# A change to a kernel

A Trainium2 kernel in Tile. Each change is traced through the code before it is run; then its result is given, and at the end why.

## The inputs

From the reference program:

~~~python
D_MODEL = 1024
BATCH = 1
SEQ = 256
DEPTH = 4
N_MIXERS = 3
HEAD_DIM = 64
ROT_DIM = HEAD_DIM // 4
ROPE_THETA = 500000.0
NORM_EPS = 1e-6
D_FF = 4 * D_MODEL
DIFF_HEADS = D_MODEL // (2 * HEAD_DIM)
DIFF_QK_WIDTH = DIFF_HEADS * 2 * HEAD_DIM
DIFF_V_DIM = 2 * HEAD_DIM
DIFF_IN = 2 * DIFF_QK_WIDTH + DIFF_HEADS * DIFF_V_DIM
DENSE_Q_BLOCK = 128
MOBA_HEADS = D_MODEL // HEAD_DIM
MOBA_BLOCK = 256
MOBA_TOPK = 3
MOBA_Q_CHUNK = 32
MOBA_IN = 3 * MOBA_HEADS * HEAD_DIM
SWA_HEADS = D_MODEL // HEAD_DIM
SWA_KV_HEADS = SWA_HEADS // 8
SWA_WINDOW = 128
SWA_Q_BLOCK = SWA_WINDOW
SWA_IN = (SWA_HEADS + 2 * SWA_KV_HEADS) * HEAD_DIM
N_DIFF = (DEPTH + 2) // 3
N_MOBA = (DEPTH + 1) // 3
N_SWA = DEPTH // 3
kernel_name = "hybrid_diff_moba_swa_sink_trunk"
_drawn_inputs = setup_inputs
def setup_inputs(seed: int = 0) -> dict:
    key = jax.random.key(seed)
    ks = jax.random.split(key, 24)
    f32 = jnp.float32
    nrm = lambda k, shape, scale: jax.random.normal(k, shape, f32) * scale
    x = jax.random.normal(ks[0], (BATCH, SEQ, D_MODEL), f32)
    positions = jnp.broadcast_to(jnp.arange(SEQ, dtype=jnp.int32)[None, :], (BATCH, SEQ))
    return {
        "x": x,
        "positions": positions,
        "attn_norm_g": 1.0 + nrm(ks[1], (DEPTH, D_MODEL), 0.02),
        "mlp_norm_g": 1.0 + nrm(ks[2], (DEPTH, D_MODEL), 0.02),
        "diff_w_in": nrm(ks[3], (N_DIFF, D_MODEL, DIFF_IN), D_MODEL ** -0.5),
        "diff_w_out": nrm(ks[4], (N_DIFF, DIFF_HEADS * DIFF_V_DIM, D_MODEL), (DIFF_HEADS * DIFF_V_DIM) ** -0.5),
        "diff_lam_q1": nrm(ks[5], (N_DIFF, HEAD_DIM), 0.1),
        "diff_lam_k1": nrm(ks[6], (N_DIFF, HEAD_DIM), 0.1),
        "diff_lam_q2": nrm(ks[7], (N_DIFF, HEAD_DIM), 0.1),
        "diff_lam_k2": nrm(ks[8], (N_DIFF, HEAD_DIM), 0.1),
        "diff_subln_g": 1.0 + nrm(ks[9], (N_DIFF, DIFF_V_DIM), 0.02),
        "moba_w_in": nrm(ks[10], (N_MOBA, D_MODEL, MOBA_IN), D_MODEL ** -0.5),
        "moba_w_out": nrm(ks[11], (N_MOBA, MOBA_HEADS * HEAD_DIM, D_MODEL), (MOBA_HEADS * HEAD_DIM) ** -0.5),
        "swa_w_in": nrm(ks[12], (N_SWA, D_MODEL, SWA_IN), D_MODEL ** -0.5),
        "swa_b_in": nrm(ks[13], (N_SWA, SWA_IN), 0.02),
        "swa_sinks": nrm(ks[14], (N_SWA, SWA_HEADS), 0.5),
        "swa_w_out": nrm(ks[15], (N_SWA, SWA_HEADS * HEAD_DIM, D_MODEL), (SWA_HEADS * HEAD_DIM) ** -0.5),
        "mlp_w_up": nrm(ks[16], (DEPTH, D_MODEL, D_FF), D_MODEL ** -0.5),
        "mlp_w_down": nrm(ks[17], (DEPTH, D_FF, D_MODEL), 0.5 * D_FF ** -0.5),
        "final_norm_g": 1.0 + nrm(ks[18], (D_MODEL,), 0.02),
    }
def setup_inputs(seed=0):
    import zlib
    import numpy as np
    out = dict(_drawn_inputs(seed))
    spreads = {}
    factors = {'mlp_norm_g': 3.19,
     'diff_subln_g': 3.591,
     'swa_b_in': 24.706,
     'swa_sinks': 20.581,
     'final_norm_g': 8.299}
    for name, (base, spread) in spreads.items():
        noise = np.random.default_rng([zlib.crc32(name.encode()), seed]).standard_normal(out[name].shape)
        drawn = base * np.exp(spread * noise) if base else spread * noise
        out[name] = __import__('jax').numpy.asarray(drawn.astype(out[name].dtype))
    for name, factor in factors.items():
        out[name] = (out[name] * factor).astype(out[name].dtype)
    return out
~~~

## The kernel

This version passes the check below. Parts that the changes do not touch are left out, as marked.

~~~python
import math
from contextlib import ExitStack
import numpy as np
import concourse.bass as bass
import concourse.tile as tile
from concourse import bass_isa, mybir
from concourse._compat import with_exitstack
from concourse.masks import make_identity
F32 = mybir.dt.float32
F32R = mybir.dt.float32r
I32 = mybir.dt.int32
AF = mybir.ActivationFunctionType
OP = mybir.AluOpType
AX = mybir.AxisListType
P = 128
D = 1024
S = 256
NT = S // P
# ... lines 19 to 25 left out
RAW = 4
SPLIT = 3
# ... lines 28 to 40 left out
def f(ap):
    return ap.bitcast(F32)
class Task:
    def __init__(self, engine, cost, do, after, lag, rank, take, order, name):
        self.lag, self.rank, self.order, self.name, self.ways = lag, rank, order, name, {engine: (cost, do)}
        self.after, self.take, self.gives, self.done = [x for x in after if x is not None], take or {}, [], 0.0
def after(x, engine):
    return x.lag if x.engine != engine else OWN if engine in ("DVE", "ACT") else 0.0
class Plan:
    def __init__(self, room):
        self.tasks, self.room, self.now, self.named = [], room, None, 0
    def add(self, engine, cost, do, after=(), lag=None, rank=1, take=None, named=True):
        lag = {"PE": 0.2, "POOL": 0.08}.get(engine, 0.13) if lag is None else lag
        t = Task(engine, cost, do, after, lag, rank, take, len(self.tasks), self.named if named else None)
        self.tasks.append(t)
        self.named += named
        return t
    def give(self, name, tasks, holder, i=0):
        back = [name, holder, i, len(tasks)]
        for t in tasks:
            t.gives.append(back)
    def forth(self, key):
        tokens = {k: [(0.0, x) for x in ids] for k, ids in self.room.items()}
        waits, ready, free, given = [len(t.after) for t in self.tasks], {}, {}, {}
# ... lines 65 to 73 left out
        for _ in self.tasks:
# ... lines 75 to 117 left out
    def back(self, last):
        waits, ready, free, held = [len(t.before) for t in self.tasks], {}, {}, [0.0] * len(self.tasks)
# ... lines 120 to 122 left out
        for _ in self.tasks:
# ... lines 124 to 151 left out
        last, found = self.forth(self.first_key), []
        for _ in range(TRIES):
# ... lines 154 to 163 left out
        self.tc, self.engine = tc, engine
# ... lines 165 to 170 left out
def trunk(ctx: ExitStack, tc: tile.TileContext, xT, gains, lams, swa_row, fng, weights, out):
    nc = tc.nc
    V, A, G, T = (Ordered(tc, x) for x in (nc.vector, nc.scalar, nc.gpsimd, nc.tensor))
    cst = ctx.enter_context(tc.tile_pool(name="cst", bufs=1))
    tiny = ctx.enter_context(tc.tile_pool(name="tiny", bufs=2))
    sb = ctx.enter_context(tc.tile_pool(name="sb", bufs=2))
# ... lines 177 to 183 left out
        return sb.tile(shape, dt, tag=f"slot{j}", name=name, bufs=1)
    def r3(n):
        return lambda t: t.rearrange("p (a b) -> p a b", a=n)
    plan = Plan({"wk": range(4), "acc": range(2), "raw": range(RAW), "w": range(SPLIT), "e": (4, 5),
                 "et": (6, 7, 12, 13), "q": (2, 3), "o": range(2), "ns": range(2), "sq": range(2)})
    add, give = plan.add, plan.give
    def act(n, do, after=(), more=0.0, **kw):
        return add("ACT", 0.105 + 0.00083 * n + more, do, after, **kw)
    def dve(n, do, after=(), more=0.0, **kw):
        return add("DVE", 0.072 + 0.00104 * n + more, do, after, **kw)
    PSUM, SCALED, SUMMED = -0.04, 0.09, 0.19
    def either(costs, to_act, to_dve, after=(), **kw):
# ... lines 196 to 199 left out
        A.activation(o, x, AF.Copy, scale=scale)
    def on_dve(o, x, scale):
        V.tensor_scalar(o, x, scale, None, op0=OP.mult)
    def pe(cost, do, after=(), rank=1, **kw):
        return add("PE", cost, do, after, rank=rank, **kw)
    main = [None, 0.0]
    def product(cost, do, after, take=None, named=True):
        main[0] = t = pe(cost, do, [*after, main[0]], 2, take=take, named=named)
        main[1] += cost
        t.done = main[1]
        return t
# ... lines 211 to 218 left out
    class Piece:
        def __init__(self, i, parts=1, loads=None, cuts=(0, 1024, 2048), split=True):
            self.i, self.hi, self.lo = i, [], []
            self.cuts, self.tiles = cuts, {}
            load = loads or []
            for h in range(len(load), parts):
                load.append(add("DMA", 3.2 / parts, lambda h=h: self.load(h, parts), load[-1:], lag=2.0,
                                take={"raw": 1} if h == 0 else None, named=h == 0))
# ... lines 227 to 231 left out
        def split(self, got):
            self.hi, self.lo = [], []
            for h, (lo, hi) in enumerate(zip(self.cuts, self.cuts[1:])):
                a = act(hi - lo, lambda h=h: self.high(h), [got[h], *self.hi[-1:]], take={"w": 1} if h == 0 else None, rank=3)
                b = dve(hi - lo, lambda h=h: self.low(h), [a], rank=3)
                self.hi.append(a)
                self.lo.append(b)
        def load(self, h, parts):
            if h == 0:
                j = plan.now.got["raw"][0]
                self.tiles["raw"] = sb.tile([P, 2048], F32, tag=f"raw{j}", name=f"raw{self.i}", bufs=1)
            s = slice(2048 * h // parts, 2048 * (h + 1) // parts)
            nc.sync.dma_start(self.tiles["raw"][:, s], weights[self.i, :, s])
        def high(self, h):
            if h == 0:
                j = plan.now.got["w"][0]
                for t in ("whi", "wlo"):
                    self.tiles[t] = sb.tile([P, 2048], F32R, tag=f"{t}{j}", name=f"{t}{self.i}", bufs=1)
            s = slice(*self.cuts[h:h + 2])
            A.activation(self.tiles["whi"][:, s], self.tiles["raw"][:, s], AF.Copy)
        def low(self, h):
            s = slice(*self.cuts[h:h + 2])
            V.tensor_tensor(self.tiles["wlo"][:, s], self.tiles["raw"][:, s], f(self.tiles["whi"][:, s]), op=OP.subtract)
        def at(self, w, n, k):
            return r3(n)(self.tiles[("whi", "wlo")[w]])[:, k]
        def ready(self, w, n, k):
            last = (k + 1) * 2048 // n
            return (self.hi, self.lo)[w][sum(c < last for c in self.cuts[1:])]
    class Form(Piece):
        def __init__(self, of, got, number):
            self.i, self.cuts, self.tiles, self.of = number, of.cuts, {}, of
            self.split(got)
        def high(self, h):
            self.tiles["raw"] = self.of.tiles["raw"]
            super().high(h)
# ... lines 267 to 274 stand in the diff
        return pieces[-1]
    def release(x):
        give("w", [main[0]], x.hi[0])
# ... lines 278 to 298 left out
    minus_half = cst.tile([P, 2 * NT], F32, name="minus_half")
    V.memset(minus_half, -0.5)
    warm = bank("p_warm")
    for _ in range(WARM):
# ... lines 303 to 316 left out
    G.affine_select(out=band[:, 1, :], in_=band[:, 1, :], compare_op=OP.is_gt, fill=NEG, base=0,
                    pattern=[[1, P]], channel_multiplier=-1)
# ... lines 319 to 325 left out
        last = [add("GIVEN", 3.3, lambda: None, lag=0.0)]
        def tiny_op(do, more=0.05):
            last[:] = [dve(0, do, last, more, rank=4)]
        def small(do, more=0.0):
# ... lines 330 to 333 left out
        lo = cst.tile([P, NT, 8], F32, name="an_lo")
# ... lines 335 to 337 left out
        part = cst.tile([P, NT, 8], F32, name="turns_part")
        for turn, bits in ((2.0 ** 16 * math.pi, 10), (2.0 * math.pi, 9), (2.0 * math.pi, 20)):
            E, step = (G, small) if bits == 10 else (V, tiny_op)
            def less(x, c, E=E, step=step):
                if E is V:
                    step(lambda: V.scalar_tensor_tensor(x, q, -c, x, op0=OP.mult, op1=OP.add))
                else:
                    step(lambda: G.tensor_scalar(part, q, -c, None, op0=OP.mult))
                    step(lambda: G.tensor_tensor(x, x, part, op=OP.add))
# ... lines 347 to 372 left out
    def lambdas(after):
        lam_init = [0.8 - 0.6 * math.exp(-0.3 * i) for i in (0, 3)]
        st = {}
        def load():
# ... lines 377 to 383 left out
        def last():
            V.tensor_tensor(nlam, st["ls"][:, 1], st["ls"][:, 0], op=OP.subtract)
            for s in range(2):
                V.tensor_scalar(nlam[:, s:s + 1], nlam[:, s:s + 1], -lam_init[s], None, op0=OP.add)
                V.tensor_scalar(sg[:, s:s + 1], sg[:, s:s + 1], 1.0 - lam_init[s], None, op0=OP.mult)
        a = add("DMA", 0.8, load, [after], lag=6.5)
# ... lines 390 to 395 stand in the diff
            self.gain, self.both, self.acc = gain, [None] * 4, None
            self.x, self.r = (cst.tile([P, NT], F32, name=f"{x}{next(norms)}") for x in ("nx", "nr"))
            self.hi, self.lo, self.last = [None] * 8, [None] * 8, None
        def part(self, d, after, on_vector=False):
            j, b = d // 2, d % 2
            def high():
                if self.both[j] is None:
                    self.both[j] = sb.tile([P, 2, 2, S], F32R, tag=f"hg{j}", name=f"hg{j}", bufs=1)
                A.activation(self.both[j][:, b, 0], hT[j][:, S * b:S * b + S], AF.Copy, scale=self.gain[:, d:d + 1])
            def low():
                V.scalar_tensor_tensor(self.both[j][:, b, 1], hT[j][:, S * b:S * b + S], self.gain[:, d:d + 1],
                                       f(self.both[j][:, b, 0]), op0=OP.mult, op1=OP.subtract)
# ... lines 408 to 415 left out
        def sum(self, j, after, rank=1):
# ... lines 417 to 419 left out
                    self.acc = sb.tile([P, 512], F32, tag="acc2", name="acc2", bufs=1)
# ... lines 421 to 433 left out
        def row(self, rank=1):
            def do():
                self.s = sb.tile([P, S], F32, tag="rows", name="rows", bufs=1)
                G.partition_all_reduce(self.s, self.acc[:, :S], P, bass_isa.ReduceOp.add)
            held = add("DVE", 0.84, lambda: None, [self.last], lag=-0.84, rank=rank)
            return add("POOL", 1.95, do, [self.last, held], rank=rank)
        def column(self, rank=1):
            x = self.x
            def do():
                s = self.s.rearrange("p (t m) -> p t m", t=NT)
                V.tensor_tensor(s, s, ident[:, None, :].to_broadcast([P, NT, P]), op=OP.mult)
                V.tensor_reduce(x, s, axis=AX.X, op=OP.add)
                V.tensor_scalar(x, x, 1.0 / D, EPS, op0=OP.mult, op1=OP.add)
            return x, dve(512, do, [self.row(rank)], 0.48, rank=rank)
        def column_by_products(self):
            x = self.x
            st = {}
            def do():
                st["p"] = bank("p_sum")
                for t in range(NT):
                    matmul(st["p"][:, P * t:P * t + P], self.acc[:, P * t:P * t + P], ones, True, True)
            def done():
                V.tensor_scalar(x, st["p"][:, :S].rearrange("p (t m) -> p t m", m=P)[:, :, 0], 1.0 / D, EPS,
                                op0=OP.mult, op1=OP.add)
            a = pe(0.45, do, [self.last], take={"wk": 1})
            z = dve(2, done, [a], 0.08)
            give("wk", [z], a)
# ... lines 461 to 467 stand in the diff
        st, last = {}, []
        count = width // 256
        per = 8 // count
        for x in range(count):
            w = piece()
# ... lines 473 to 475 left out
    def projected(n, w, st, ks, width=512, order=PRODUCTS):
        per, done = 2048 // width, []
        for at, (t, k, a, b) in enumerate((t, k, a, b) for k in ks for a, b in order for t in range(NT)):
            def do(t=t, k=k, a=a, b=b):
                if not st:
                    st["p"] = two_banks("p_in")
                matmul(st["p"][:, t, :width], n.both[k // 2][:, k % 2, a, P * t:P * t + P], w.at(b, per, k % per),
                       k + a + b == 0, k == 7 and (a, b) == order[-1])
# ... lines 484 to 486 left out
    def first_two(n):
        made, st, done, order = [], ({}, {}), ([], []), PRODUCTS[::2] + PRODUCTS[1:2]
        def load(y, h, parts, last):
            return add("DMA", 3.4 / parts, lambda: made[y].load(h, parts), last, lag=2.0, take={"raw": 1} if h == 0 else None)
        loads, last = [[] for _ in range(4)], []
# ... lines 492 to 516 left out
        ta = sb.tile([P, NT, nsub, 16], F32, tag="ropea", name="ropea", bufs=1)
        tb = sb.tile([P, NT, nsub, 16], F32, tag="ropeb", name="ropeb", bufs=1)
# ... lines 519 to 527 left out
    def scores(q, k, both, mask, sinks, sums_of, after, begin=None):
        st = {}
# ... lines 530 to 571 left out
        st = {}
        def do():
            st["p"] = bank("p_t")
            for j in range(3):
                transpose(st["p"][:, P * j:P * j + P], e()[:, 1 + P * j:1 + P * j + P])
# ... lines 577 to 594 left out
        t.ways["POOL"] = 0.14 + 0.00234 * n, lambda: do(G.tensor_copy)
        return t
    def turn(src, n, after):
        st = {}
        def do():
            st["p"] = bank("p_qk")
            for b in range(n):
                for t in range(NT):
                    transpose(st["p"][:, S * b + P * t:S * b + P * t + P], src(b, t))
# ... lines 604 to 608 left out
            def high():
                j = plan.now.got["q"][0]
                self.high = sb.tile([P, 2, S], F32R, tag=f"u{j - 2}", name="qh", bufs=1)
                self.both = room(j, [P, 2, 2, S], "qhl", F32R)
                A.activation(self.high, p(), AF.Copy, scale=0.125)
            def low():
                if not both:
                    V.scalar_tensor_tensor(self.both[:, 0], p(), 0.125, f(self.high), op0=OP.mult, op1=OP.subtract)
                    return
                for h, s in enumerate(HALVES):
                    V.scalar_tensor_tensor(self.both[s, :, h], p()[s], 0.125, f(self.high[s]), op0=OP.mult, op1=OP.subtract)
# ... lines 620 to 629 left out
        def high():
            for h, s in enumerate(HALVES):
                A.activation(keys.tiles[0][s, :n, h, :], p()[s], AF.Copy)
        def low():
            for h, s in enumerate(HALVES):
                o = keys.tiles[1][HALVES[1 - h] if keys.both else s, :n, h, :]
                V.tensor_tensor(o, p()[s], f(keys.tiles[0][s, :n, h, :]), op=OP.subtract)
# ... lines 637 to 639 left out
        hi = add("ACT", 0.36 + 0.0017 * S * n, high, [a])
        lo = dve(2 * S * n, low, [hi], 0.3)
# ... lines 642 to 683 left out
                ss = st["ss"] = tiny.tile([P, 2 * NT], F32, tag="ss", name="ss")
# ... lines 685 to 691 left out
                V.scalar_tensor_tensor(st["ss"], st["ss"], 1.0 / P, el, op0=OP.mult, op1=OP.add)
# ... lines 693 to 704 left out
            def high():
                st["both"] = room(14 + g, [P, 2, 2, S], "oo", F32R)
                A.activation(st["both"][:, :, 0], r3(2)(st["q"]), AF.Copy, scale=gain)
            def low():
                V.scalar_tensor_tensor(st["both"][:, :, 1], r3(2)(st["q"]), gain, f(st["both"][:, :, 0]),
                                       op0=OP.mult, op1=OP.subtract)
# ... lines 711 to 725 left out
    class Heads:
# ... lines 727 to 757 left out
        def pair(self, g, v, shared, after):
            st = {}
            def values():
# ... lines 761 to 771 left out
            def high():
                st["both"] = room(14 + g, [P, 2, 2, S], "oo", F32R)
                A.activation(st["both"][:, :, 0], r3(2)(st["p"]), AF.Copy)
            def low():
                V.tensor_tensor(st["both"][:, :, 1], r3(2)(st["p"]), f(st["both"][:, :, 0]), op=OP.subtract)
            a = pe(1.5, values, [*(self.ready[2 * g + b, c] for b in range(2) for c in range(2)), *after],
                   take={"wk": 1})
            for c in range(2):
                give("et", [a], self.turn[g, c])
            hi = act(512, high, [a], PSUM)
            lo = dve(512, low, [hi])
            give("wk", [lo], a)
            for b in range(2):
# ... lines 785 to 791 stand in the diff
        v, vr, qk, queries, firsts = [], [], {}, [], []
        heads = Heads(causal, None) if mixer else Diff(slot)
        two = None
        for at, c in enumerate((0, 1, "v", 2, 3, "v")):
            if i == 0 and at < 2:
                two = two or first_two(n)
                p, last, begin = two[at]
# ... lines 799 to 805 stand in the diff
                    if not to:
                        to.append(room(8 + at // 3, [P, NT, 512], "v") if c == "v" else room(c % 2, [P, NT, 512], "qk"))
                    scaled(to[0][:, t, :], p(t), n.r[:, t:t + 1])
                got.append(either((0.58, 0.68), lambda evict=evict: evict(on_act), lambda evict=evict: evict(on_dve),
                                  [*last, r, *got], rank=-1))
            give("acc", got, begin)
# ... lines 812 to 832 left out
    def windowed(n, r, keys):
        st = {}
        def load():
# ... lines 836 to 839 left out
        loaded = add("DMA", 2.0, load, [main[0]], lag=2.0)
        negated = dve(0, lambda: V.tensor_scalar(st["rest"][:, 272:288], st["rest"][:, 256:272], -1.0, None, op0=OP.mult),
                      [loaded])
# ... lines 843 to 849 left out
        for c, (width, other, pairs) in enumerate(((512, S, (0,)), (256, 0, (1,)), (512, 0, (2, 3)))):
            p, last, begin = proj(n, width)
# ... lines 852 to 880 left out
    def joined(o, p, after):
        st = {}
        def cross():
            st["c"] = r3(2)(sb.tile([P, 512], F32, tag="cross", name="cross"))
            A.activation(st["c"], p()[..., S:], AF.Copy)
        a = act(512, cross, after, PSUM, rank=-1)
        return dve(512, lambda: V.tensor_tensor(o(), p()[..., :S], st["c"], op=OP.add), [a], 0.1, rank=-1)
    def out_proj(parts, n):
        banks, adds, begins = {}, [], []
        for g in range(4):
# ... lines 891 to 894 left out
            for a, d in order:
                def do(a=a, d=d, w=w, g=g):
                    if d // 4 not in banks:
                        banks[d // 4] = two_banks(f"p_d{d // 4}")
                    c, x = slice(P * d, P * d + P), parts[2 * g + a][2]
                    mm3(banks[d // 4][:, d // 2 % 2, S * (d % 2):S * (d % 2) + S], w.at(0, 2, a)[:, c], w.at(1, 2, a)[:, c],
                        x(0), x(1), g + a + d % 2 == 0, g + a == 4)
# ... lines 902 to 905 left out
                if g == 3 and a and d % 4 == 3:
                    for j in (d // 2 - 1, d // 2):
                        s = dve(512, lambda j=j: V.tensor_tensor(hT[j], banks[j // 2][:, j % 2], hT[j], op=OP.add), [t],
                                rank=3)
                        adds.append(s)
                        n.part(2 * j, [s])
                        n.part(2 * j + 1, [s])
                    give("acc", adds[-2:], begins[d // 4])
            release(w)
        return adds
    class Sums:
# ... lines 917 to 923 stand in the diff
                both = room(g - 1, [P, 2, 2, 2, P], "uu", F32R)
                self.tiles.update({"a": both[:, 0], 1: both[:, 1]})
            def high_a():
                open_()
                A.activation(self.tiles["a"][:, 0], half(x, 0), AF.Copy)
            def low_a():
                V.tensor_tensor(self.tiles["a"][:, 1], half(x, 0), f(self.tiles["a"][:, 0]), op=OP.subtract)
            hi = act(256, high_a, [a], named=False)
            self.ready["a"] = dve(256, low_a, [hi], named=False)
            def raw(i):
# ... lines 934 to 954 stand in the diff
            st = {}
            turn = (0, 1) if g % 2 == 0 else (1, 0)
            order = [(b, part, k) for part in turn for b in range(2) for k in range(8)]
            if g == 0:
                order = [(b, part, 4 * q + k) for q in range(2) for part in turn for k in range(4) for b in range(2)]
            for at, (b, part, k) in enumerate(order):
                def do(b=b, part=part, k=k, w=w, st=st, turn=turn):
                    if not st:
# ... lines 963 to 976 stand in the diff
                st["u"] = sb.tile([P, 512], F32, tag=f"u{g % 2}", name="u", bufs=1)
                V.scalar_tensor_tensor(st["u"], st["t"], 0.0, st["t"], op0=OP.max, op1=OP.mult)
            def high(st=st, g=g):
                st["both"] = room(g, [P, 2, 2, S], "uu", F32R)
# ... lines 981 to 990 stand in the diff
                    plan.named += 2
                    then(g)
                    us += [None, None]
                    continue
# ... lines 995 to 1006 stand in the diff
        ends = main[0]
        def turns(x):
            if x == 0:
                res.extend(room(16 + t, [P, D], f"res{t}") for t in range(NT))
            squares.append(sb.tile([P, 2, 512], F32, tag=f"hg{2 + x}", name="squares", bufs=1))
            for j in range(2):
                V.transpose(squares[x][:, j], hT[2 * x + j])
        def moved(x, a):
            of = squares[x][32 * a:32 * a + 32].rearrange("p j (b t q k) -> p t q (j b) k", b=2, t=NT, q=4)
            for t in range(NT):
                for q in range(4):
                    to = res[t][32 * q:32 * q + 32, 512 * x:512 * x + 512].rearrange("p (c a k) -> p a c k", c=4, a=4)
                    A.activation(to[:, a], of[:, t, q], AF.Copy)
        for x in range(2):
            z = dve(1024, lambda x=x: turns(x), [ends, last], 0.1, named=False)
            for a in range(4):
# ... lines 1023 to 1029 stand in the diff
            x = cst.tile([P, NT], F32, name="fx")
            r = cst.tile([P, NT], F32, name="fr")
            def load():
# ... lines 1033 to 1039 stand in the diff
                y = res[0][t][:, lo:hi]
                V.scalar_tensor_tensor(y, p()[:, lo % 512:lo % 512 + hi - lo], factor[0][:, t:t + 1], y, op0=OP.mult, op1=OP.add)
            def square():
# ... lines 1043 to 1049 stand in the diff
            else:
                plan.named += 1
            gained[t].append(dve(hi - lo, lambda: V.tensor_tensor(
                last[t][:, lo:hi], res[0][t][:, lo:hi], st["grow"][:, lo:hi], op=OP.mult), [a]))
            return a
        def gathered(t, p, after):
            def do():
                y = res[0][t][:, 512:]
                V.scalar_tensor_tensor(y, p(), factor[0][:, t:t + 1], y, op0=OP.mult, op1=OP.add)
            return dve(512, do, [after, res[1]], 0.15, named=False)
        def send(t):
            o = slice(t, t + 1)
            rows = slice(P * t, P * t + P)
            def mean():
                V.scalar_tensor_tensor(x[:, o], ss[:, t, 0:1], EPS, ss[:, t, 1:2], op0=OP.add, op1=OP.add)
            def rest():
# ... lines 1066 to 1068 left out
            def power():
# ... lines 1070 to 1080 left out
            if t:
                a = dve(256, rest, [a, *ends_of[t]], 0.15, named=False)
            a = add("POOL", 0.55, power, [a])
            if t:
                act(384, left, [a, *gained[t]], SCALED)
                dve(320, right, [a, *gained[t]], SCALED)
# ... lines 1087 to 1115 stand in the diff
            if x not in sums:
                if x in (1, 5, 3, 8):
                    sums[x] = bank(f"p_{x}")
                else:
                    both = two_banks("p_last")
                    sums.update({y: both[:, j] for j, y in enumerate((6, 7) if x in (6, 7) else (2, 4))})
            return sums[x]
        def taken(x):
            if x in begin:
                return None
            for y in ((x,) if x in (1, 5, 3, 8) else (6, 7) if x in (6, 7) else (2, 4)):
                begin[y] = None
            return {"wk": 1} if x in (1, 5, 3, 8) else {"acc": 1}
        def start(x):
# ... lines 1130 to 1152 stand in the diff
            release(w)
        def plain(w, c, q, last):
            nonlocal z
            ends = []
# ... lines 1157 to 1160 left out
            for t, k, lo, hi in steps:
                apart, x = c and last and t and not n, ((2, 4), (3, 8))[c][t]
                new = k == 0 if apart else start(x)
                def do(t=t, k=k, lo=lo, hi=hi, apart=apart, new=new, x=x):
                    if apart and lo + k == 0:
                        sums.update({(1, x): bank("p_end", x // S) for x in (0, S)})
                    u, s = us[4 * q + k][1](), slice(P * t, P * t + P)
                    mm3((sums[1, lo] if apart else bank_of(x))[:, lo:hi], u[:, 0, s], u[:, 1, s],
                        w.at(0, 4, k)[:, lo:hi], w.at(1, 4, k)[:, lo:hi], new, last and k == 3)
                take = {"wk": 2} if apart and lo + k == 0 else None if apart else taken(x)
                z = product(0.68 if hi - lo > S else 0.36, do, [us[4 * q + k][0], w.ready(1, 4, k), *(read[-2:-1] if take and x == 2 else [])],
                            take, named=lo == 0)
                if take and not apart:
                    begin[x] = z
                if last and k == 3:
                    ends.append((t, lo, hi, z))
            release(w)
            return ends
        def shared():
            x = {}
            def first():
                for y, tag in enumerate(("cross", "cross", "relu")):
                    x[y] = sb.tile([P, 512], F32, tag=tag, name="common")
                if n:
                    res[0].extend(room(16 + t, [P, D], f"y{t}") for t in range(NT))
                A.activation(x[0], sums[1], AF.Copy)
            def into(t, c, y):
                def do():
                    o, by = res[0][t][:, 512 * c:512 * c + 512], factor[0][:, t:t + 1]
                    if n:
                        V.tensor_scalar(o, x[y], by, None, op0=OP.mult)
                    else:
                        V.scalar_tensor_tensor(o, x[y], by, o, op0=OP.mult, op1=OP.add)
# ... lines 1194 to 1200 left out
            b = dve(512, add_to(1, 5, 0), [a, at[5]], named=False)
            ready.append(dve(512, into(0, 1, 1), [b], named=False))
            a = c = dve(512, add_to(0, 7, 0), [b, at[7]], named=False)
            ready.append(dve(512, into(1, 0, 0), [a], named=False))
            a = dve(512, add_to(2, 5, 0), [a], named=False)
            give("wk", [a], begin[5])
# ... lines 1207 to 1246 stand in the diff
                    banks[t] = bank("p_y")
                for j in js:
                    for b in range(2):
                        at = S * (j % 2) + P * b
                        transpose(banks[t][:, at:at + P], y[t][:, S * j + P * b:S * j + P * b + P])
            return pe(0.225 * len(js), do, after, take={"wk": 1} if new else None, named=False)
        def added(t, j, after):
            def do():
                o = hT[j].rearrange("p (b t m) -> p b t m", b=2, t=NT)[:, :, t]
                V.tensor_tensor(o, r3(2)(banks[t][:, S * (j % 2):S * (j % 2) + S]), o, op=OP.add)
# ... lines 1257 to 1262 left out
        if c == 0:
            both = [mixed(t, 0, 512, [ends[-1][-1]]) for t in range(NT)]
            give("acc", both, begin[2])
            turns = [turned_back(t, js, [both[t]], True) for t in range(NT)]
            adds = [[added(t, j, [turns[t]]) for j in js] for t in range(NT)]
        else:
            first = mixed(0, 0, 512, [ends[0][-1]])
# ... lines 1270 to 1276 stand in the diff
                z = turned_back(1, js[i:i + 1], [rest[i], z], i == 0)
                turns += [z] * (i == 0)
                adds[1].append(added(1, js[i], [z]))
        for t in range(NT):
            give("wk", adds[t], turns[t])
# ... lines 1282 to 1285 left out
    for i in range(DEPTH):
        plan.named = (0, 2032, 3996, 5764)[i]
# ... lines 1288 to 1292 left out
        held = {}
        def then(g):
# ... lines 1295 to 1297 left out
            if g == 2:
                factor = cst.tile([P, NT], F32, name=f"factor{i}")
                x, a = n.column()
                held["factor"] = (factor, dve(0, lambda: V.reciprocal(factor, x), [a]))
                if i + 1 == DEPTH:
                    other = cst.tile([P, 1], F32, name="other")
                    add("POOL", 0.6, lambda: G.tensor_tensor(other, factor[:, :1], minus_half[:, :1], op=OP.pow),
                        [held["factor"][1]])
            elif g == 3 and i + 1 == DEPTH:
                plan.named += 8
        forms = []
        us = up_proj(n, then, forms)
# ... lines 1310 to 1315 stand in the diff
    q, k, v = by_pairs(a[..., :1024]), a[..., 1024:1152], a[..., 1152:]
    return np.concatenate([v, k, q[..., :256]], axis=-1), q[..., 256:512], q[..., 512:]
def weight_pieces(arr):
    out = []
    def rows(w):
        out.append(w.reshape(-1, P, w.shape[1]).transpose(1, 0, 2).reshape(P, 2048))
    for i in range(DEPTH):
        mixer, slot = i % 3, i // 3
# ... lines 1324 to 1330 left out
        else:
# ... lines 1332 to 1336 left out
            for w, h in order:
                rows(w[512 * h:512 * h + 512])
        for g in range(4):
            rows(wo[256 * g:256 * g + 256])
# ... lines 1341 to 1350 stand in the diff
    from concourse.bass_utils import run_bass_kernel_spmd
    def arr(name):
        return np.asarray(inputs[name])
    def blocks(g):
        return np.ascontiguousarray(np.moveaxis(g.reshape(*g.shape[:-1], 8, P), -1, 0))
# ... lines 1356 to 1375 left out
    res = run_bass_kernel_spmd(nc, [arrays], core_ids=[0])
    return np.asarray(res.results[0]["out"])[None]
~~~

## The check

Each version is built for the chip and then run in the instruction-level simulator with its race detector on. The run must end, and the outputs must be finite and agree with the reference within bounds. A version can fail by a data race, a semaphore race, a deadlock, NaN or inf, wrong values, a read of memory that it has not written, or a refusal by the build. The simulator fills memory that was never written with NaN and refuses most reads of bytes that still belong to an earlier tile. Tile gives a tile its slot at its first write; tiles of one tag take their slots in the order in which the code first writes them, while other ready work may be reordered; a deadlock over slots is found when the kernel is built.

## Change 1, to the kernel above

~~~diff
--- before.py
+++ after.py
@@ -267,8 +267,8 @@
     def less(o, x, y, after):
         def do(h):
             s = slice(1024 * h, 1024 * h + 1024)
-            V.tensor_tensor(o.tiles["raw"][:, s], x.tiles["raw"][:, s], y.tiles["raw"][:, s], op=OP.subtract)
-        return [dve(1024, lambda h=h: do(h), [x[h] for x in after], rank=3, named=False) for h in range(2)]
+            G.tensor_tensor(o.tiles["raw"][:, s], x.tiles["raw"][:, s], y.tiles["raw"][:, s], op=OP.subtract)
+        return [add("POOL", 2.7, lambda h=h: do(h), [x[h] for x in after], rank=3, named=False) for h in range(2)]
     pieces = []
     def piece(**kw):
         pieces.append(Piece(len(pieces), **kw))
@@ -390,6 +390,13 @@
         a = dve(512, first, [a], 0.2, rank=4)
         a = act(4, lambda: A.activation(st["ls"], st["ls"], AF.Exp), [a], 1.2, rank=4)
         return dve(0, last, [a], 0.4, rank=4)
+    def rsqrt(y, x, n):
+        t = tiny.tile([P, n], F32, tag="nw", name="nw", bufs=6)
+        V.tensor_scalar(y.bitcast(I32), x.bitcast(I32), -0.5, 1597463007.0, op0=OP.mult, op1=OP.add)
+        for _ in range(3):
+            V.tensor_tensor(t, y, y, op=OP.mult)
+            V.scalar_tensor_tensor(t, t, -0.5, x, op0=OP.mult, op1=OP.mult)
+            V.scalar_tensor_tensor(y, t, 1.5, y, op0=OP.add, op1=OP.mult)
     norms = iter(range(100))
     class Normed:
         def __init__(self, gain):
@@ -461,7 +468,9 @@
             return x, z
         def factor(self, by_products):
             x, a = self.column_by_products() if by_products else self.column()
-            return add("POOL", 0.8, lambda: G.tensor_tensor(self.r, x, minus_half[:, :NT], op=OP.pow), [a])
+            if by_products == "power":
+                return add("POOL", 0.8, lambda: G.tensor_tensor(self.r, x, minus_half[:, :NT], op=OP.pow), [a])
+            return dve(0, lambda: rsqrt(self.r, x, NT), [a], 1.8)
     PRODUCTS = ((0, 0), (1, 0), (0, 1))
     STEPS = (0.2267, 0.12)
     def proj(n, width):
@@ -785,7 +794,8 @@
                 self.parts[2 * g + b] = (hi, lo, lambda x, b=b: st["both"][:, b, x])
     def mixer_layer(i, n):
         mixer, slot = i % 3, i // 3
-        r = n.factor(False) if i else None
+        r = n.factor(True) if i else None
+        plan.named += i > 0
         keys = Keys(True, [main[0]])
         if mixer == 2:
             return windowed(n, r, keys)
@@ -799,7 +809,7 @@
             else:
                 p, last, begin = proj(n, 512)
             if r is None:
-                r = n.factor(True)
+                r = n.factor("power")
             to, got = [], []
             for t in range(NT):
                 def evict(scaled, t=t, to=to, c=c, at=at, p=p):
@@ -917,7 +927,7 @@
         def __init__(self, g, first, second, forms):
             self.ready, self.tiles = {}, {}
             (a, x), (b, y) = first, second
-            tags = (("y", 2), ("y", 2), ("ropea", 1)) if g == 1 else (("o", 2), ("o", 2), ("ropeb", 1))
+            tags = {1: (("y", 2), ("y", 2), ("ropea", 1)), 3: (("o", 2), ("o", 2), ("ropeb", 1))}.get(g)
             def half(of, i):
                 return r3(2)(of["u"])[:, :, P * i:P * i + P]
             def open_():
@@ -934,21 +944,37 @@
                 return self.raws[(i - 1) // 2][:, (i - 1) % 2]
             def sums():
                 self.raws = [sb.tile([P, 2, 2, P], F32, tag="ns", name="sums", bufs=2) for _ in range(2)]
-                for i, (tag, bufs) in enumerate(tags):
-                    self.tiles[2 + i] = sb.tile([P, 2, 2, P], F32R, tag=tag, name="ss", bufs=bufs)
                 V.tensor_tensor(raw(1), half(x, 1), half(y, 1), op=OP.add)
                 V.tensor_tensor(raw(2), raw(1), half(x, 0), op=OP.subtract)
             def others():
                 V.tensor_tensor(raw(3), half(x, 0), half(x, 1), op=OP.subtract)
                 V.tensor_tensor(raw(4), half(y, 0), raw(2), op=OP.subtract)
-            s = dve(512, sums, [a, b, hi, *(forms[-1].ready.values() if forms else [])], 0.15, named=False)
+            s = dve(512, sums, [a, b, hi, *(x for y in forms[-1:] for x in y.ready.values())], 0.15, named=False)
             s = dve(512, others, [s], 0.15, named=False)
             self.used = [s, self.ready["a"]]
-            for i in range(1, 5):
-                hi = act(256, lambda i=i: A.activation(self.tiles[i][:, 0], raw(i), AF.Copy), [s], named=False)
-                self.ready[i] = dve(256, lambda i=i: V.tensor_tensor(
-                    self.tiles[i][:, 1], raw(i), f(self.tiles[i][:, 0]), op=OP.subtract), [hi], named=False)
-    def up_proj(n, then, forms=None):
+            def tiles():
+                if tags:
+                    for i, (tag, bufs) in enumerate(tags):
+                        self.tiles[2 + i] = sb.tile([P, 2, 2, P], F32R, tag=tag, name="ss", bufs=bufs)
+                else:
+                    two = sb.tile([P, 2, 2, 2, P], F32R, tag=f"hg{(g - 13) // 2}", name="ss", bufs=1)
+                    self.tiles.update({2: two[:, 0], 3: two[:, 1]})
+                    self.tiles[4] = sb.tile([P, 2, 2, P], F32R, tag="relu", name="ss")
+            def high(i):
+                if i == 1:
+                    tiles()
+                A.activation(self.tiles[i][:, 0], raw(i), AF.Copy)
+            def low(i):
+                V.tensor_tensor(self.tiles[i][:, 1], raw(i), f(self.tiles[i][:, 0]), op=OP.subtract)
+            def split(after):
+                hi = None
+                for i in range(1, 5):
+                    hi = act(256, lambda i=i: high(i), [s, hi, *after], named=False, rank=1)
+                    self.ready[i] = dve(256, lambda i=i: low(i), [hi], named=False)
+            self.split = split
+            if tags:
+                split([])
+    def up_proj(n, then, forms):
         us, pair, read, done, used = [], {}, [None, None], [], {}
         for g in range(16):
             w = piece()
@@ -963,14 +989,14 @@
                         st["p"] = two_banks("p_up")
                     block_step(st["p"][:, b], w.at(part, 8, k)[:, P * b:P * b + P], n.both[k // 2][:, k % 2], part,
                                k == 0 and part == turn[0], k == 7 and part == turn[1])
-                held = [read[-2]] if forms is not None and at == 0 else []
+                held = [read[-2]] if at == 0 else []
                 t = product(STEPS[part], do, [n.lo[k], w.ready(part, 8, k), *held], {"acc": 1} if at == 0 else None)
                 begin = t if at == 0 else begin
             release(w)
             def sum_to(st=st):
                 st["t"] = sb.tile([P, 512], F32, tag="relu", name="relu")
                 return r3(2)(st["t"])
-            a = joined(sum_to, lambda st=st: st["p"], [t, *(done[-2:-1] if forms is not None else [])])
+            a = joined(sum_to, lambda st=st: st["p"], [t, *done[-2:-1]])
             read.append(a)
             give("acc", [a], begin)
             def squared(st=st, g=g):
@@ -981,10 +1007,12 @@
                 A.activation(st["both"][:, :, 0], r3(2)(st["u"]), AF.Copy)
             def low(st=st):
                 V.tensor_tensor(st["both"][:, :, 1], r3(2)(st["u"]), f(st["both"][:, :, 0]), op=OP.subtract)
-            done.append(dve(512, squared, [a, *(used[g - 2] if forms is not None and g > 1 else [])]))
+            done.append(dve(512, squared, [a, *(used[g - 2] if g > 1 else [])]))
             a = done[-1]
-            if forms is not None and g < 4:
+            if g < 4 or g > 11:
                 if g % 2:
+                    if g == 15:
+                        forms[2].split([main[0], *done])
                     forms.append(Sums(g, pair, (a, st), forms))
                 pair = (a, st)
                 if g % 2 == 0:
@@ -995,12 +1023,12 @@
             a = act(512, high, [a])
             a = dve(512, low, [a])
             used[g] = [a]
-            if forms and g in (1, 3):
+            if g in (1, 3, 13, 15):
                 used[g] = used[g - 1] = [a, *forms[-1].used]
             us += [(a, lambda st=st, b=b: st["both"][:, b]) for b in range(2)]
             then(g)
-        if forms is not None:
-            forms.append(read)
+        forms[3].split([main[0]])
+        forms.append(read)
         return us
     def stream_by_tokens():
         res, squares, last = [], [], None
@@ -1023,7 +1051,7 @@
                 last = add("ACT", 1.7, lambda x=x, a=a: moved(x, a), [z, last], named=False)
         return res, last
     def down_proj(us, factor, forms, n=None):
-        st, last, res, loaded = {}, [], ([], None), None
+        st, last, res = {}, [], ([], None)
         if n is None:
             res = stream_by_tokens()
             ss = cst.tile([P, NT, 4], F32, name="fss")
@@ -1033,7 +1061,6 @@
                 last.extend(sb.tile([P, D], F32, tag=f"hg{t}", name=f"last{t}", bufs=1) for t in range(NT))
                 st["grow"] = sb.tile([P, D], F32, tag="hg2", name="grow", bufs=1)
                 nc.sync.dma_start(st["grow"], bcast(fng, D))
-            loaded = add("DMA", 1.0, load, [factor[1], res[1]], lag=2.0)
         squares, gained, ends_of = {0: [], 1: []}, {0: [], 1: []}, {}
         def ended(t, p, lo, hi, part, after):
             def scaled():
@@ -1043,7 +1070,7 @@
                 sq = sb.tile([P, 512], F32, tag="sq", name="sq")
                 A.activation(sq[:, :hi - lo], res[0][t][:, lo:hi], AF.Square, scale=1.0 / math.sqrt(D),
                              accum_out=ss[:, t, part:part + 1])
-            a = dve(hi - lo, scaled, [*after, res[1], loaded], 0.15)
+            a = dve(hi - lo, scaled, [*after, res[1]], 0.15)
             ends_of[t] = [a]
             if hi - lo > S or lo % 512 == 0:
                 squares[t].append(act(hi - lo, square, [a], SUMMED))
@@ -1087,29 +1114,32 @@
             else:
                 act(D, whole, [a, *gained[t]], SCALED)
                 plan.named += 1
-        b11, b12 = piece(split=False), piece(split=False)
-        early = [piece()]
-        b22 = piece(split=False)
-        early.append(piece())
-        b21 = piece(split=False)
-        early += [piece(), piece()]
-        got11, got12, got22, got21 = (x.got for x in (b11, b12, b22, b21))
-        part, read = {}, forms[-1]
-        part[1] = Form(b11, got11, 1)
-        t1 = less(b11, b12, b11, [got12, part[1].lo])
-        part[5] = Form(b11, t1, 5)
-        t3 = less(b12, b22, b12, [got22, t1])
-        t2 = less(b11, b22, b11, [got22, part[5].lo])
-        part[6] = Form(b11, t2, 6)
-        part[7] = Form(b12, t3, 7)
-        part[3] = Form(b22, got22, 3)
-        t4 = less(b11, b21, b11, [got21, part[6].lo])
-        part[4] = Form(b11, t4, 4)
-        part[2] = Form(b21, got21, 2)
-        give("raw", [part[4].lo[1]], b11.loaded)
-        give("raw", [part[7].lo[1]], b12.loaded)
-        give("raw", [part[3].lo[1], t2[1], t3[1]], b22.loaded)
-        give("raw", [part[2].lo[1], t4[1]], b21.loaded)
+        def quad(plains):
+            b11, b12 = piece(split=False), piece(split=False)
+            early = [piece()]
+            b22 = piece(split=False)
+            early.append(piece())
+            b21 = piece(split=False)
+            early += [piece() for _ in range(plains - 2)]
+            got11, got12, got22, got21 = (x.got for x in (b11, b12, b22, b21))
+            part = {}
+            part[1] = Form(b11, got11, 1)
+            t1 = less(b11, b12, b11, [got12, part[1].lo])
+            part[5] = Form(b11, t1, 5)
+            t3 = less(b12, b22, b12, [got22, t1])
+            t2 = less(b11, b22, b11, [got22, part[5].lo])
+            part[6] = Form(b11, t2, 6)
+            part[7] = Form(b12, t3, 7)
+            t4 = less(b11, b21, b11, [got21, part[6].lo])
+            part[3] = Form(b22, got22, 3)
+            part[4] = Form(b11, t4, 4)
+            part[2] = Form(b21, got21, 2)
+            give("raw", [part[4].lo[1]], b11.loaded)
+            give("raw", [part[7].lo[1]], b12.loaded)
+            give("raw", [part[3].lo[1], t2[1], t3[1]], b22.loaded)
+            give("raw", [part[2].lo[1], t4[1]], b21.loaded)
+            return part, early
+        read = forms[-1]
         left = {1: "a", 2: (0,), 3: 4, 4: (1,), 5: 1, 6: 2, 7: 3}
         sums, at, begin, began, z = {}, {}, {}, set(), None
         def bank_of(x):
@@ -1130,23 +1160,24 @@
             new = x not in began
             began.add(x)
             return new
-        def strassen(i):
+        def strassen(i, part, of):
             nonlocal z
             w = part[i]
             for k in range(4):
-                g, b = k // 2, k % 2
+                g, b = 2 * of + k // 2, k % 2
+                odd = 12 * of + 2 * (k // 2) + 1
                 form, new = left[i], start(i)
-                def do(k=k, g=g, b=b, form=form, new=new):
+                def do(k=k, g=g, b=b, form=form, new=new, odd=odd):
                     if isinstance(form, tuple):
-                        u, s = us[4 * g + 2 + b][1](), slice(P * form[0], P * form[0] + P)
+                        u, s = us[2 * odd + b][1](), slice(P * form[0], P * form[0] + P)
                         hi, lo = u[:, 0, s], u[:, 1, s]
                     else:
                         x = forms[g].tiles[form]
                         hi, lo = x[:, 0, b], x[:, 1, b]
                     mm3(bank_of(i), hi, lo, w.at(0, 4, k), w.at(1, 4, k), new, False)
-                need = us[4 * g + 2 + b][0] if isinstance(form, tuple) else forms[g].ready[form]
+                need = us[2 * odd + b][0] if isinstance(form, tuple) else forms[g].ready[form]
                 take = taken(i)
-                z = product(0.68, do, [need, w.ready(1, 4, k), *(read[-1:] if i == 6 else [])], take, named=False)
+                z = product(0.68, do, [need, w.ready(1, 4, k), *(read[-1:] if i == 6 and take else [])], take, named=False)
                 if take:
                     begin[i] = z
                 at[i] = z
@@ -1207,40 +1238,48 @@
             give("acc", [c], begin[6])
             ready.append(dve(512, into(1, 1, 2), [a], named=False))
             return ready
-        strassen(1)
-        strassen(5)
-        plain(early[0], 0, 2, False)
-        strassen(6)
-        strassen(7)
-        plain(early[1], 0, 3, False)
-        strassen(3)
-        strassen(4)
-        plain(early[2], 0, 4, False)
-        strassen(2)
-        ready = shared()
-        plain(early[3], 0, 5, False)
-        before_end = None
-        for c in range(2):
-            for q in range(6 - 4 * c, 8):
-                ends = plain(piece(), c, q, q == 7)
-                if c and q == 6 and not n:
-                    before_end = gathered(1, lambda: sums[8], z)
-            if n:
-                back(c, ends, ready, n, begin, sums, res[0], factor[0])
-                continue
-            for t, lo, hi, end in ends:
-                ended(t, lambda t=t, lo=lo, hi=hi, c=c: sums[1, lo] if c and t else sums[((2, 4), (3, 8))[c][t]],
+        def ended_by(c):
+            for t, lo, hi, end in ends[c]:
+                ended(t, lambda t=t, lo=lo: sums[1, lo] if c and t else sums[((2, 4), (3, 8))[c][t]],
                       512 * c + lo, 512 * c + hi, c + (lo > 0),
-                      [*ready, *([ends[-1][-1]] if c == 0 else [end, before_end] if t else [end])])
+                      [*ready, loaded, *([ends[c][-1][-1]] if c == 0 else [end, before_end] if t else [end])])
                 if c and hi == 512:
                     send(t)
+        part, early = quad(4)
+        for i, p in ((1, None), (5, 0), (6, None), (7, 1), (3, None), (4, 2), (2, 3)):
+            strassen(i, part, 0)
+            if p is not None:
+                plain(early[p], 0, 2 + p, False)
+        part, early = quad(4)
+        ends, before_end = {}, None
+        for i, p in ((1, None), (5, 0), (6, None), (7, 1), (4, None), (2, None), (3, 2), (None, 3)):
+            if i:
+                strassen(i, part, 1)
+            if i == 7:
+                ready = shared()
+            if i == 2:
+                ends[0] = [(t, 0, 512, z) for t in range(NT)]
+                if n:
+                    back(0, ends[0], ready, n, begin, sums, res[0], factor[0])
+                    loaded = None
+                else:
+                    loaded = add("DMA", 1.0, load, [factor[1], res[1], z], lag=2.0)
+                    ended_by(0)
+            if p is not None:
+                ends[1] = plain(early[p], 1, 2 + p, p == 3)
+            if p == 2 and not n:
+                before_end = gathered(1, lambda: sums[8], z)
+        if n:
+            back(1, ends[1], ready, n, begin, sums, res[0], factor[0])
+        else:
+            ended_by(1)
     def back(c, ends, ready, n, begin, sums, y, factor):
         banks = {}
-        def mixed(t, lo, hi, after):
+        def mixed(t, lo, hi, after, lag=None):
             def do():
                 o = y[t][:, 512 * c + lo:512 * c + hi]
                 V.scalar_tensor_tensor(o, sums[((2, 4), (3, 8))[c][t]][:, lo:hi], factor[:, t:t + 1], o, op0=OP.mult, op1=OP.add)
-            return dve(hi - lo, do, [*ready, *after], 0.15, named=False)
+            return dve(hi - lo, do, [*ready, *after], 0.15, named=False, lag=lag)
         def turned_back(t, js, after, new):
             def do():
                 if new:
@@ -1270,7 +1309,7 @@
             give("wk", [first], begin[3])
             turns = [turned_back(0, js, [first], True)]
             adds = [[added(0, j, [turns[0]]) for j in js], []]
-            rest = [mixed(1, x, x + S, [ends[1][-1]]) for x in (0, S)]
+            rest = [mixed(1, x, x + S, [ends[1][-1]], 0.6) for x in (0, S)]
             give("wk", rest, begin[8])
             z = None
             for i in range(2):
@@ -1310,6 +1349,16 @@
         n = Normed(gv[:, 0, i + 1, :]) if i + 1 < DEPTH else None
         down_proj(us, held["factor"], forms, n)
     plan.run()
+    ts=sorted([t for t in plan.tasks if t.engine=='PE'],key=lambda t:t.start)
+    e=0; tot=0
+    for t in ts:
+        g=t.start-e
+        if g>0.02:
+            tot+=g
+            why=max(t.after,key=lambda x:x.end+(x.lag if x.engine!='PE' else 0),default=None)
+            print('GAP %.2f at %.2f o%s why %s o%s'%(g,e,t.name,why and why.engine,why and why.name))
+        e=max(e,t.end)
+    print('GAPTOT %.2f pe end %.2f all %.2f'%(tot,e,max(t.end for t in plan.tasks)))
 def by_pairs(a):
     return np.moveaxis(a.reshape(*a.shape[:-1], 2, 8, HD), -3, -2).reshape(a.shape)
 def swa_columns(a):
@@ -1341,10 +1390,11 @@
         up, down = arr("mlp_w_up")[i], arr("mlp_w_down")[i]
         for g in range(16):
             rows(up[:, 256 * g:256 * g + 256])
-        a, b = (np.concatenate([down[x:x + 256], down[x + 512:x + 768]]) for x in (0, 256))
-        at = [down[512 * q:512 * q + 512, 512 * c:512 * c + 512] for c in range(2) for q in range(2, 8)]
-        for w in (a[:, :512], a[:, 512:], at[0], b[:, 512:], at[1], b[:, :512], *at[2:]):
-            rows(w)
+        for c in range(2):
+            a, b = (np.concatenate([down[x:x + 256], down[x + 512:x + 768]]) for x in (3072 * c, 3072 * c + 256))
+            at = [down[512 * q:512 * q + 512, 512 * c:512 * c + 512] for q in range(2, 6)]
+            for w in (a[:, :512], a[:, 512:], at[0], b[:, 512:], at[1], b[:, :512], *at[2:]):
+                rows(w)
     return out
 def kernel(**inputs):
     import concourse.bacc as bacc
~~~

### Trace

1. Hunks in order.
 - `less`: the two half subtractions move from V to G, on `raw{j}` tiles, columns 0–1023 and 1024–2047.
 - `rsqrt`: new helper; tile `nw` in `tiny`, bufs 6, plus an int32 view of `x` and `y`.
 - `factor`: `"power"` keeps G pow, otherwise DVE `rsqrt`. `mixer_layer` asks for `factor(True)`, which uses PSUM bank `p_sum` ("wk").
 - `Sums`: g 13 and 15 join g 1 and 3; new tiles under `hg0`/`hg1` and `relu`; a deferred `split`.
 - `up_proj`: `forms` is always a list, with index and wait changes.
 - `down_proj`: `quad` is built twice, `strassen(i, part, of)`, a new product order, `ended_by`, a later `load`.
 - `back`: one lag. `plan.run`: a gap printout. `weight_pieces`: rows 3072–4095 become a second quad.

2. `less` on G: `G.tensor_tensor(o.tiles["raw"][:, s], x..., y..., op=OP.subtract)` has fp32 operands in SBUF only, legal on GpSimd. `t1` writes b11 in place from b12 and b11, the same elements. Do the eight cores race? Each element is read and written in its own partition, so no core reads another's partitions. `t1` waits on `part[1].lo`, the last reader of the old b11. Closed.

3. `rsqrt`: is a float constant on int bits sound? Bits near 1.065e9 become fp32 (the Trainium skill states that integer operands on the Vector engine are converted and exact only below 2^24). A loss of about 64 units in the bits is relative 1e-5 or so. The seed is 1597463007 − bits/2. Three passes do `t=y*y; t=-0.5*t*x; y=(t+1.5)*y`, the proper Newton step. A seed error of 3.5% falls to roughly 0.2%, 5e-6, then rounding. `t` is written before it is read, `y` by the seed. Numerically sound.

4. `factor(True)` for i>0 runs `column_by_products`: it takes a "wk" bank, the matmuls use `self.acc` after `self.last`, and DVE drains it and gives the bank back. The path was already used for layer 0. Truthiness of `"power"` also selects it. Closed.

5. Indices. With `of`=1: k=0,1 gives odd=13, `us[26+b]`; k=2,3 gives odd=15, `us[30+b]`; `forms` index 2 and 3. Every g appends two entries to `us`, so 26 is g=13's. For `of`=0: odd 1, 3, `us[2]`, `us[6]`, as before. Plains cover q=2..5, `us[8..23]`, groups 4–11. Weights: c=1 takes 3072:3328 with 3584:3840 for a, and 3328:3584 with 3840:4096 for b, matching g 12/14 and 13/15. The load order a0, a1, at0, b1, at1, b0, at2, at3 matches `quad(4)`: b11, b12, early, b22, early, b21, two more. Correct.

6. PSUM accumulation across quads: `began` survives both quads, so `start(i)` is true once per bank, and the second quad adds to the same banks. `plain` with c=1 uses banks 3 and 8; bank 8 is taken in the second quad. That makes banks 1, 5, 3, 8 in four "wk", and two "acc" pairs. It fits.

7. `hg0`/`hg1`: `[P,2,2,2,P]` F32R is 4096 bytes, equal to `hg{j}`'s `[P,2,2,S]`. They still hold the normed input read by up_proj. `forms[2].split([main[0], *done])` comes after the last product of g=15, so the readers precede. Forms 2 and 3 die at strassen 6 and 7, before `load` opens `last` under hg0/hg1 after strassen 2. Closed by the `z` in `[factor[1], res[1], z]`.

8. `ns` tag, two slots, two tiles per Sums: g=15's `sums` waits on `forms[-1:]`'s `ready.values()`, filled because `forms[2].split` runs before `Sums(15)`. Closed.

9. `relu` tag, default bufs=2. First writes in order: ..., t14, t15, `forms[2].tiles[4]`, `forms[3].tiles[4]`, then `x[2]` of `shared()` with tag `"relu"`. The first two waits are covered by `*done` and by `s`. Which read frees form 4? `left[3] = 4`: `strassen(3, part, 1)`. The second order is 1, 5+p0, 6, 7+p1, 4, 2, 3+p2, p3, and `shared()` is called at i == 7, before 4, 2 and 3. Its write of `x[2]` is `dve(512, add_to(2, 5, 0), [a])`, with no wait on `at[3]`. So two `relu` slots are held by form 4 tiles until strassen 3, while a third tile asks for a slot from about strassen 7 onward. The plan's room lists have no "relu" entry, so the plan does not see it.

10. Is that only a delay? DVE work goes through `Ordered`, whose body is left out; its name and use indicate program order. The strassen 3 products need `w.ready(1, 4, k)`, the DVE `low` of `part[3]`. Its "w" token is one of `SPLIT = 3`. While 7 runs, the tokens hold 7, p1 and part 4; 7's release admits part 2; p1's release admits part 3. Plain p1 is 8 × 0.68 = 5.4 µs after 7 ends, then an ACT half costs about 0.95, so `part[3]`'s first low is near 6.4 µs at the earliest. After 7, the `x[2]` write needs two DVE steps, the add of bank 7 and the add itself, with `into` likely between them, about 0.6 each; earlier adds of 6 and 5 need only strassen 6 and 5. With part 2's split (2.2) ahead it still lands around 4–6 µs.

11. Consequence: DVE stands at the `x[2]` write waiting for a `relu` slot; the slot waits for strassen 3's k=0,1 matmuls; those wait for `part[3].lo`, behind `x[2]` on DVE. The cycle is closed. Could the plan place the low first? Only if DVE lags more than computed; rank handling is in left-out lines.

12. `ended`/`loaded`: `loaded` is set before either `ended_by` call. `back(0, ...)` is called once 2 and 4 are final, for banks 2 and 4. In order.

13. Gap printout: `t.start` and `x.end` are set in left-out lines; the Trainium skill does not say anything on this, and no failure can be drawn from it.

14. Ranking: the one fault found is the missing order between the third `relu` tile and strassen 3 of the second quad, met at build as a slot deadlock. The arithmetic, indices and banks hold. The forecast is a deadlock, with doubt only over the unseen schedule.

Verdict before the run: it deadlocks (chance of passing: 27 in 100).

### Result

The version deadlocked.

~~~text
DeadlockException: Deadlock detected!
Tile raw49_2802 (needed by I-2803, InstDMACopy from kernel.py::244) is waiting for a slot of tag 'raw1' of pool 'sb' (bufs=1); all of that tag's slots are held by raw40_2497.
Tile kpad_2956 (needed by I-2958, InstMemset from kernel.py::167) is waiting for a slot of tag 'slot10' of pool 'sb' (bufs=1); all of that tag's slots are held by uu_2107.
Tile raw50_2857 (needed by I-2858, InstDMACopy from kernel.py::244) is waiting for a slot of tag 'raw0' of pool 'sb' (bufs=1); all of that tag's slots are held by raw46_2737.
Tile common_2666 (needed by I-2785, InstTensorTensor from kernel.py::167) is waiting for a slot of tag 'relu' of pool 'sb' (bufs=2); all of that tag's slots are held by ss_2392, ss_2490.
Tile raw51_2878 (needed by I-2879, InstDMACopy from kernel.py::244) is waiting for a slot of tag 'raw2' of pool 'sb' (bufs=1); all of that tag's slots are held by raw47_2763.
Tile raw52_2912 (needed by I-2913, InstDMACopy from kernel.py::244) is waiting for a slot of tag 'raw3' of pool 'sb' (bufs=1); all of that tag's slots are held by raw48_2786.
Tile whi46_2813 (needed by I-2815, InstActivation from kernel.py::167) is waiting for a slot of tag 'whi1' of pool 'sb' (bufs=1); all of that tag's slots are held by whi4_2788.
If the tiles on a line above must be live at the same time, raise bufs= for their tag or give some of them another tag.
  line 1424, in kernel: with tile.TileContext(nc) as tc:
~~~

## Trying a fix

Steps 9 to 11 found it: common_2666 is `x[2]`; ss_2392 and ss_2490 are the two `tiles[4]` that `strassen(3, part, 1)` reads last. A repair can end that wait. The 2048-byte tag "sq" suits: its printed later use follows `ready`, and earlier norm uses likely end long before.

~~~diff
--- before.py
+++ after.py
@@ -1211,5 +1211,5 @@
             x = {}
             def first():
-                for y, tag in enumerate(("cross", "cross", "relu")):
+                for y, tag in enumerate(("cross", "cross", "sq")):
                     x[y] = sb.tile([P, 512], F32, tag=tag, name="common")
                 if n:
~~~

With `x[2]` in "sq", its write no longer waits for strassen 3, so DVE can go on to the low halves behind it, and the waits on whi1 and raw1 dissolve. No space is added, since `square` already opens [P, 512] F32 tiles under that tag with the pool's two slots. The risk is a left-out use of "sq" that still lives at `shared()`, or a second fault behind this one; neither shows in the printed lines. Chance of passing: 77 in 100.

The patched version passed the check.

The run confirms that taking `x[2]` out of `relu` is enough for the check; the patched version was not run on a chip. The patch cures the fault for the check and gives up no part of the change. That earlier norm uses of "sq" end in time was the try's guess at left-out lines; the pass supports it without showing those lines. Another place to mend would be the tag of form 4 in `tiles`.

## Why change 1 failed

A tile waits until a slot of its tag is free, and a slot is free only after the last use of the tile in it. Before the change, form 4 lay under `ropea` or `ropeb`, so no form tile stood in `relu` when `shared()` asked for its slot.

On a chip. The build stops while the instructions are being ordered, so no program exists and nothing reaches a chip.

The trace in hindsight. Step 9 decided it: two form tiles hold `relu`, and a third tile is asked for before strassen 3. Steps 10 and 11 are false on the low half that closes the cycle. By the order in which pieces are made, `raw40` and `raw43` are b11 and b22 of the second quad in layer 0. The message has `raw46`, `raw40`, `raw47` and `raw48` in the four raw slots, so `raw43` has given its slot back and `part[3].lo`, which reads it, did not stand behind `x[2]`. What is still held is `raw40` and `whi4_2788`, the tiles of `part[4]`. Each product waits for `main[0]`, so strassen 3 comes after strassen 4, and strassen 4 needs `part[4].lo`. That this low half stands behind the `x[2]` write on DVE is inferred from `Ordered`, whose body is left out.

The result settles step 14's doubt over the schedule.

To carry over. When a change puts new tiles under an existing tag, count every later tile of that tag that is first written before the last reader of the new ones, and check that the writer does not stand ahead of work that reader needs.
